# A change to a kernel

A Trainium2 kernel in raw Bass. Each change is traced through the code before it is run; then its result is given, and at the end why.

## The inputs

From the reference program:

~~~python
D_MODEL = 1024
BATCH = 1
SEQ = 1024
DEPTH = 1
DEC_BATCH = 1
DEC_SEQ = 256
PAST_LEN = 128
F32 = jnp.float32
HEAD_DIM = 64
MIX_WIDTH = D_MODEL
N_HEADS_A = MIX_WIDTH // (2 * HEAD_DIM)
WIDTH_A = N_HEADS_A * HEAD_DIM
N_HEADS_B = MIX_WIDTH // (2 * HEAD_DIM)
N_KV_B = N_HEADS_B // 4
WIDTH_B = N_HEADS_B * HEAD_DIM
KV_WIDTH_B = N_KV_B * HEAD_DIM
IN_COLS = 3 * WIDTH_A + WIDTH_B + 2 * KV_WIDTH_B
SPLITS = (WIDTH_A, 2 * WIDTH_A, 3 * WIDTH_A, 3 * WIDTH_A + WIDTH_B, 3 * WIDTH_A + WIDTH_B + KV_WIDTH_B)
DILATED_PATTERNS = ((128, 1), (512, 4), (2048, 16))
ROPE_THETA = 500000.0
ROPE_DIMS_A = HEAD_DIM // 4
AXIAL_THETA = 10000.0
GRID_W = 64
Q_BLOCK = 128
N_GROUPS = 4
EXPERTS_PER_GROUP = 8
N_EXPERTS = N_GROUPS * EXPERTS_PER_GROUP
TOP_K_IN_GROUP = 2
D_EXPERT = D_MODEL // 2
MOE_BLOCK = 128
EPS = 1e-6
NEG = -1e30
kernel_name = 'hybrid_dilated_axial_hmoe_encoder'
_drawn_inputs = setup_inputs
def setup_inputs(seed: int = 0) -> dict:
    key = jax.random.key(seed)
    ks = jax.random.split(key, 26)
    D = D_MODEL
    nrm = jax.random.normal
    return {
        'x_prompt': nrm(ks[0], (BATCH, SEQ, D), F32),
        'x_sample': nrm(ks[1], (DEC_BATCH, DEC_SEQ, D), F32),
        'c_prompt': nrm(ks[2], (BATCH, D), F32),
        'c_sample': nrm(ks[3], (DEC_BATCH, D), F32),
        'ln1_g': 1.0 + 0.05 * nrm(ks[4], (DEPTH, D), F32),
        'ln2_g': 1.0 + 0.05 * nrm(ks[5], (DEPTH, D), F32),
        'w_ada': 0.5 * D ** -0.5 * nrm(ks[6], (DEPTH, D, 6 * D), F32),
        'b_ada': 0.02 * nrm(ks[7], (DEPTH, 6 * D), F32),
        'w_in': D ** -0.5 * nrm(ks[8], (DEPTH, D, IN_COLS), F32),
        'w_out': MIX_WIDTH ** -0.5 * nrm(ks[9], (DEPTH, MIX_WIDTH, D), F32),
        'qn_g': 1.0 + 0.05 * nrm(ks[10], (DEPTH, HEAD_DIM), F32),
        'kn_g': 1.0 + 0.05 * nrm(ks[11], (DEPTH, HEAD_DIM), F32),
        'on_a_g': 1.0 + 0.05 * nrm(ks[12], (DEPTH, WIDTH_A), F32),
        'on_b_g': 1.0 + 0.05 * nrm(ks[13], (DEPTH, WIDTH_B), F32),
        'w_rg': D ** -0.5 * nrm(ks[14], (DEPTH, D, N_GROUPS), F32),
        'b_rg': 0.01 * nrm(ks[15], (DEPTH, N_GROUPS), F32),
        'w_re': D ** -0.5 * nrm(ks[16], (DEPTH, D, N_EXPERTS), F32),
        'b_re': 0.01 * nrm(ks[17], (DEPTH, N_EXPERTS), F32),
        'w1': D ** -0.5 * nrm(ks[18], (DEPTH, N_EXPERTS, D, D_EXPERT), F32),
        'w3': D ** -0.5 * nrm(ks[19], (DEPTH, N_EXPERTS, D, D_EXPERT), F32),
        'w2': D_EXPERT ** -0.5 * nrm(ks[20], (DEPTH, N_EXPERTS, D_EXPERT, D), F32),
        'lnf_g': 1.0 + 0.05 * nrm(ks[21], (D,), F32),
        'w_adaf': 0.5 * D ** -0.5 * nrm(ks[22], (D, 2 * D), F32),
        'b_adaf': 0.02 * nrm(ks[23], (2 * D,), F32),
    }
def setup_inputs(seed=0):
    import zlib
    import numpy as np
    out = dict(_drawn_inputs(seed))
    spreads = {}
    factors = {'ln1_g': 4.974,
     'ln2_g': 3.299,
     'qn_g': 8.0,
     'kn_g': 8.0,
     'on_a_g': 4.43,
     'on_b_g': 4.625,
     'b_rg': 37.895,
     'b_re': 8.0}
    for name, (base, spread) in spreads.items():
        noise = np.random.default_rng([zlib.crc32(name.encode()), seed]).standard_normal(out[name].shape)
        drawn = base * np.exp(spread * noise) if base else spread * noise
        out[name] = jnp.asarray(drawn.astype(out[name].dtype))
    for name, factor in factors.items():
        out[name] = (out[name] * factor).astype(out[name].dtype)
    return out
~~~

## The kernel

This version passes the check below. Parts that the changes do not touch are left out, as marked.

~~~python
from contextlib import ExitStack
import numpy as np
import concourse.bass as bass
from concourse import mybir
F32 = mybir.dt.float32
F32R = mybir.dt.float32r
BF16 = mybir.dt.bfloat16
I32 = mybir.dt.int32
ALU = mybir.AluOpType
ACT = mybir.ActivationFunctionType
AX = mybir.AxisListType
P = 128
D = 1024
KC = D // P
S0, S1 = 1024, 256
T = S0 + S1
NT = T // P
NT0 = S0 // P
HD = 64
NHA = NHB = 8
NKVB = 2
NKH = NHA + NKVB
WA = NHA * HD
IN_COLS = 3 * WA + WA + 2 * NKVB * HD
EPS = 1e-6
NG, EPG, NE, FE = 4, 8, 32, 512
HALF = 512
# ... lines 28 to 31 left out
WIN = 256
NOV = (2 * T) // P - 1
NBLK = NE + NOV
NRAW, NEXTRA = 12, 8
BLOCKS = [(0, 512), (512, 1024), (1024, 1536), (1536, 2048), (2048, 2304)]
class Steps:
    def __init__(self, eng, sem):
        self.eng, self.sem, self.base, self.n = eng, sem, 0, 0
# ... lines 40 to 50 left out
class Memory:
# ... lines 52 to 58 left out
    def sb(self, name, shape, dt=F32):
        return self.ctx.enter_context(self.nc.sbuf_tensor(f"{self.prefix}_{name}", shape, dt))
    def ps(self, name, shape=(P, 512), dt=F32):
        return self.ctx.enter_context(self.nc.psum_tensor(f"{self.prefix}_{name}", list(shape), dt))
    def sem(self, name):
        self.owned.append(self.nc.alloc_semaphore(f"{self.prefix}_{name}"))
        return self.owned[-1]
    def sems(self, name, n):
        return [self.sem(f"{name}{i}") for i in range(n)]
def make_identity(nc, eng, ident, sem):
    eng.memset(ident[:], 0.0).then_inc(sem, 1)
    eng.wait_ge(sem, 1)
# ... lines 71 to 114 stand in the diff
            for v in range(NV):
                pool.dma_start(row[:, v, :], b_ada[v * D:(v + 1) * D].unsqueeze(0).to_broadcast([2, D])).then_inc(bias_loaded[v], 16)
            pool.dma_start(norm_w[:], ln1_g[:].unsqueeze(0).to_broadcast([2, D])).then_inc(norm_w_loaded, 16)
# ... lines 118 to 121 left out
            pool.wait_ge(row_ready, 1)
            pool.dma_start(mods[:, 0, :], row[:, 0, :]).then_inc(row_stored, 16)
            pool.wait_ge(scaled, 1)
            pool.dma_start(mods[:, 1, :], row[:, 1, :]).then_inc(row_stored, 16)
            pool.wait_ge(row_stored, 32)
        @block.scalar
        def _(act):
            act.wait_ge(c_loaded, 16)
# ... lines 130 to 139 stand in the diff
                dve.wait_ge(ring_used, (v + 1) * KC)
                dve.wait_ge(bias_loaded[v], 16)
                dve.tensor_tensor(row[:, v, :], row[:, v, :], pm[v][:], ALU.add).then_inc(row_ready, 1)
            dve.wait_ge(row_ready, 2)
            dve.wait_ge(norm_w_loaded, 16)
            dve.scalar_tensor_tensor(out=row[:, 1, :], in0=row[:, 1, :], scalar=1.0, in1=norm_w[:], op0=ALU.add, op1=ALU.mult
                                     ).then_inc(scaled, 1)
            for n in range(NWC):
# ... lines 148 to 154 stand in the diff
            pe.wait_ge(id_made, 2)
            for k in range(KC):
                mm = pe.transpose(pc[:, 2 * k:2 * k + 2], c_sb[:, k:D:KC], ident[:])
            mm.then_inc(cT_ready, 1)
            pe.wait_ge(cT_copied, 1)
            for n in range(NC):
                v, k = divmod(n, KC)
                pe.wait_ge(ring_loaded[n % NR], 16 * (n // NR + 1))
# ... lines 163 to 166 left out
class First:
    def __init__(self, m):
        self.x, self.rope = m.sb("x", [P, 2, D]), m.sb("rope", [P, 2, 160])
        self.a1, self.sh1, self.gqk = m.sb("a1", [P, D]), m.sb("sh1", [P, D]), m.sb("gqk", [P, 2, HD])
        self.x_loaded, self.rope_loaded = m.sems("x_loaded", 2), m.sems("rope_loaded", 2)
        self.mods_loaded = m.sem("mods_loaded")
    def load_tiles(self, sp, x_all, rope_tab, qn_g, kn_g):
        for t in range(2):
            sp.dma_start(self.x[:, t, :], x_all[t * P:(t + 1) * P, :]).then_inc(self.x_loaded[t], 16)
            sp.dma_start(self.rope[:, t, :], rope_tab[t * P:(t + 1) * P, :]).then_inc(self.rope_loaded[t], 16)
        sp.dma_start(self.gqk[:, 0, :], qn_g[:].unsqueeze(0).to_broadcast([P, HD])).then_inc(self.mods_loaded, 16)
        sp.dma_start(self.gqk[:, 1, :], kn_g[:].unsqueeze(0).to_broadcast([P, HD])).then_inc(self.mods_loaded, 16)
    def load_mods(self, sp, mods, s):
# ... lines 180 to 186 stand in the diff
        x_loaded, rope_loaded, mods_loaded = first.x_loaded, first.rope_loaded, first.mods_loaded
        h = m.sb("h", [P, D])
        hT_hi, hT_lo = m.sb("hT_hi", [P, 2, KC, P], F32R), m.sb("hT_lo", [P, 2, KC, P], F32R)
# ... lines 190 to 196 stand in the diff
        neghalf, eps = m.sb("neghalf", [P, 8]), m.sb("eps", [P, 8])
        tp = m.ps("tp", (P, D))
        pp = [m.ps(f"pp{n}") for n in range(5)]
        names = ("const_made", "ss_ready", "ms_ready", "rstd_ready", "h_mul", "h_ready", "tp_ready",
                 "hi_ready", "hT_ready", "reduced", "ms8_ready", "rs8_ready", "dve_own")
        (const_made, ss_ready, ms_ready, rstd_ready, h_mul, h_ready, tp_ready, hi_ready, hT_ready, reduced,
         ms8_ready, rs8_ready, dve_own) = (m.sem(n) for n in names)
        proj_ready, copied, squared = m.sems("proj_ready", 5), m.sems("copied", 5), m.sems("squared", 5)
        staged, stored = m.sems("staged", 5), m.sems("stored", 5)
        block = ctx.enter_context(nc.Block())
        bank_read = copied[:3] + squared[3:]
        LAST = NT - 1
        PLACE = (slice(0, 512), slice(512, 1024), None, slice(1024, 1536), slice(1536, 1792))
        vectors = [(w_ada, b_ada, v * D, {4: ln2_g}.get(v)) for v in range(2, 6)] + [(w_adaf, b_adaf, 0, None), (w_adaf, b_adaf, D, lnf_g)]
        PARTS = [(v, part) for v in range(len(vectors)) for part in range(D // CW)]
        SCALED = [i for i, (v, _) in enumerate(PARTS) if vectors[v][3] is not None]
        NSLOT = len(PARTS) * KC // KS
        ring = m.sb("ring", [P, NR, KS, CW])
# ... lines 215 to 222 stand in the diff
        def order(last):
            return (3, 4, 0, 1, 2) if last else (0, 1, 2, 3, 4)
        stores = [(q_dram, 0, WA), (k_dram, 0, WA), (v_dram, 0, VA), (q_dram, WA, WA)]
        @block.sync
        def _(sp):
# ... lines 228 to 231 left out
            def load_ring(i):
                part, c = divmod(i, KC // KS)
# ... lines 234 to 239 left out
            def load_bias(i):
                v, part = PARTS[i]
                _, b, c0, norm = vectors[v]
                cols = slice(c0 + part * CW, c0 + (part + 1) * CW)
                if i >= 2:
                    sp.wait_ge(row_stored, 16 * (i - 1))
                sp.dma_start(row[:, i % 2, :], b[cols].unsqueeze(0).to_broadcast([2, CW])).then_inc(bias_loaded[i % 2], 16)
                if i in SCALED:
                    if SCALED.index(i):
                        sp.wait_ge(scaled, SCALED.index(i))
                    sp.dma_start(norm_w[:], norm[part * CW:(part + 1) * CW].unsqueeze(0).to_broadcast([2, CW])).then_inc(norm_w_loaded, 16)
            def store_row(i):
                v, part = PARTS[i]
# ... lines 253 to 259 stand in the diff
            load_bias(0)
            load_bias(1)
            def body(t, b, u, s_next, last):
# ... lines 263 to 266 left out
                if peeled and t == NT0 - 2:
                    sp.wait_ge(h_ready, NT0)
                    first.load_mods(sp, mods, 1)
                for n in order(last):
# ... lines 271 to 277 stand in the diff
                        load_bias(slot // 2 + 1)
                    if n == 4:
                        sp.wait_ge(staged[4], t + 2)
                        sp.dma_start(k_dram[bass.ts(t, P), WA:WA + 128], stage[:, 1536:1664]).then_inc(stored[4], 16)
                        sp.dma_start(v_dram[bass.ts(t, P), VA:VA + 128], stage[:, 1664:1792]).then_inc(stored[4], 16)
# ... lines 283 to 288 left out
                    rows = values[:].rearrange("p h d -> p (h d)") if n == 2 else stage[:, PLACE[n]]
# ... lines 290 to 320 left out
        def _(act):
# ... lines 322 to 332 left out
            def body(t, b, u, s_next, last):
                if not last:
                    square(t + 1, 1 - b, u + b)
                for n in order(last):
                    lo, hi = BLOCKS[n]
                    act.wait_ge(proj_ready[n], t + 1)
                    act.wait_ge(stored[n], (t + 1) * (16 if n < 4 else 32))
                    if n == 2:
                        act.copy(values[:, :, 0:HD], pp[n][:].rearrange("p (h d) -> p h d", d=HD)).then_inc(copied[n], 1)
                    else:
                        act.copy(stage[:, PLACE[n]], pp[n][:, 0:hi - lo]).then_inc(copied[n], 1)
                    if n >= 3:
                        w = (512, 128)[n - 3]
                        act.wait_ge(staged[7 - n], t + 1)
                        act.activation(sq[:, 0:w], pp[n][:, 0:w], ACT.Square, scale=HD ** -0.5).then_inc(squared[n], 1)
                    if n == 2 and not last:
                        split_hi(t + 1, 1 - b)
            for n in range(5):
                act.sem_inc(stored[n], 16 if n < 4 else 32)
            act.sem_inc(staged[4], 1)
            tiles(act, body)
        @block.vector
        def _(dve):
            own = Steps(dve, dve_own)
            def make_h(t, b, u, s):
# ... lines 358 to 362 left out
                dve.tensor_tensor(h[:], h[:], sh1[:], ALU.add).then_inc(h_ready, 1)
            def split_lo(t, b):
                dve.wait_ge(hi_ready, t + 1)
                dve.tensor_tensor(hT_lo[:, b].rearrange("p k t -> p (k t)"), tp[:],
# ... lines 367 to 373 stand in the diff
                dve.wait_ge(staged[(4, 0)[n]], t + 1 + int(last and n == 0))
                dve.wait_ge(rope_loaded[b], (u + 1) * 16)
# ... lines 376 to 379 left out
                dve.tensor_tensor(v[:, :, 0:16], a, c, ALU.add).then_inc(staged[n], 1)
            def norm_b(t, b, u, n, last):
# ... lines 382 to 398 left out
                dve.tensor_tensor(t1[:, 0:W].rearrange("p (h d) -> p h d", d=HD), v3, cos, ALU.mult)
                for c in range(2):
                    step = dve.tensor_tensor(s5[:, :, :, c, :], v5[:, :, :, 1 - c, :],
                                             sin[:, :, c, :].unsqueeze(1).to_broadcast([P, H, 2, 16]), ALU.mult)
                own.did(step)
# ... lines 404 to 415 stand in the diff
            split_lo(0, 0)
            def body(t, b, u, s_next, last):
                if not last:
# ... lines 419 to 426 stand in the diff
                        split_lo(t + 1, 1 - b)
            tiles(dve, body)
        @block.tensor
        def _(pe):
# ... lines 431 to 437 left out
            def modulate(i):
                if i >= NSLOT:
# ... lines 440 to 449 stand in the diff
            for n in range(5):
                pe.sem_inc(bank_read[n], 1)
            def body(t, b, u, s_next, last):
                pe.wait_ge(hT_ready, t + 1)
                for n in order(last):
                    lo, hi = BLOCKS[n]
                    pe.wait_ge(bank_read[n], t + 1)
                    for k in range(KC):
                        for a, w in ((hT_hi, w_hi), (hT_hi, w_lo), (hT_lo, w_hi)):
                            mm = pe.matmul(pp[n][:, 0:hi - lo], a[:, b, k, :], w[:, k, lo:hi],
                                           start=(k == 0 and w is w_hi and a is hT_hi),
                                           stop=(k == KC - 1 and a is hT_lo))
                    mm.then_inc(proj_ready[n], 1)
                    if n == 2 and not last:
                        transposes(t + 1)
                    modulate(5 * t + order(last).index(n))
            tiles(pe, body)
def stage_dilated(nc, kT_b, kL_b, v2_b, parts_b, qT_b, ident_f, ident, fold, q_dram, k_dram, v_dram, count_tab, branches, y_dram):
    near_dram, far_dram = branches
    HP, STEPS = NHA // 2, NT0 + 1
    LAST = NHA * STEPS
    PAD = 64
    KW = PAD + S0 + PAD + S1
    SAMPLE = PAD + S0 + PAD
    NGR = STEPS
    with ExitStack() as ctx:
# ... lines 476 to 495 left out
        q_loaded, k_loaded, stored = m.sems("q_loaded", HP), m.sems("k_loaded", HP), m.sems("stored", 2)
# ... lines 497 to 499 left out
        TURNS_B = [(0, "k", 0), (0, "k", 4), (0, "low", 0), (0, "low", 4), (0, "q", 0), (1, "k", 0), (1, "k", 4), (1, "low", 0),
# ... lines 501 to 506 left out
        def _(sp):
            def load_heads(hp):
                cols = slice(hp * P, (hp + 1) * P)
# ... lines 510 to 707 left out
        def _(pe):
# ... lines 709 to 738 left out
            def scores(n):
# ... lines 740 to 745 left out
                for x in range(2):
                    if i == NT0:
                        rows, keys = slice(S0 + x * P, S0 + (x + 1) * P), slice(SAMPLE, SAMPLE + WIN)
                    elif x == 0:
                        rows, keys = slice(i * P, (i + 1) * P), slice(i * P, i * P + WIN)
                    else:
                        g, c = divmod(i, 4)
                        rows, keys = slice(g * 512 + c, (g + 1) * 512, 4), slice(PAD + c, PAD + S0, 4)
# ... lines 754 to 764 left out
            def values(n):
# ... lines 766 to 789 left out
            for n in range(LAST):
# ... lines 791 to 800 left out
                if n:
                    values(n - 1)
            values(LAST - 1)
# ... lines 804 to 816 stand in the diff
        parts, qT = (parts0, m.sb("parts", [P, NHB, 2, HD], F32R)), (qT0, m.sb("qT", [P, G, P], F32R))
        s, prob = m.sb("s", [P, 2, S0]), m.sb("prob", [P, 2, S0])
        p_hi, p_lo = m.sb("p_hi", [P, 2, NT0, G, P], F32R), m.sb("p_lo", [P, 2, NT0, G, P], F32R)
        oT = m.sb("oT", [P, 2, G, P])
        neg_max, den, rden = m.sb("neg_max", [P, 2, G]), m.sb("den", [P, 4, G]), m.sb("rden", [P, 2, G])
# ... lines 822 to 829 left out
        ot, gp = m.ps("ot"), m.ps("gp")
        names = ("consts", "mso_ready", "rso_ready", "normed", "q_hi", "q_lo", "used", "qT_kept", "scores_ready", "masked", "exped",
                 "pv_ready", "oT_kept", "rden_ready", "o_ready", "gapped", "weighted", "summed", "rsum_ready", "merged", "lowest")
        (consts, mso_ready, rso_ready, normed, q_hi, q_lo, used, qT_kept, scores_ready, masked, exped, pv_ready, oT_kept, rden_ready,
         o_ready, gapped, weighted, summed, rsum_ready, merged, lowest) = (m.sem(n) for n in names)
        tp_ready, hi_kept, lo_kept = m.sems("tp_ready", 2), m.sems("hi_kept", 2), m.sems("lo_kept", 2)
        q_loaded, stored, joined, parts_loaded = (m.sems("q_loaded", 2), m.sems("stored", 2), m.sems("joined", 2),
                                                  m.sems("parts_loaded", 2))
# ... lines 838 to 844 stand in the diff
        TURN = {(kind, u): i for i, (_, kind, u) in enumerate(SHARED)}
        def shared_at(n):
            return [(kind, u) for at, kind, u in SHARED if at == n]
        def halves(dst, u, hh, half):
            c = NT0 // 2
            if hh is not None:
                return dst[:, u % 2, half * c:(half + 1) * c, hh, :], tp[half][:].rearrange("p (c t) -> p c t", t=P)
            return (dst[:, u % 2, 0:2, 2 * half:2 * half + 2, :], tp[half][:].rearrange("p (h c t) -> p c h t", h=2, t=P))
# ... lines 853 to 863 stand in the diff
            for t in range(NT):
                if t + 2 < NT:
                    sp.wait_ge(q_lo, max(t, 1))
                    load_q(t + 2)
                if t + 1 < NT:
                    if t >= 1:
# ... lines 870 to 878 stand in the diff
        @block.gpsimd
        def _(pool):
            pool.memset(zero[:], 0.0).then_inc(consts, 1)
            pool.memset(neghalf[:], -0.5).then_inc(consts, 1)
            def split_q(t):
                pool.wait_ge(q_loaded[t % 2], 16 * ((t - 1) // 2 + 1 if t % 2 else t // 2))
                v = q[:, t % 2, :].rearrange("p (h d) -> p h d", d=HD)
                if t >= 2:
                    pool.wait_ge(used, TURN["q", 2 * (t - 2) + 1] + 1)
                pool.tensor_copy(parts[t % 2][:, :, 0, :], v).then_inc(q_hi, 1)
                pool.wait_ge(q_hi, t)
# ... lines 890 to 900 stand in the diff
                pool.wait_ge(rsum_ready, t + 1)
                if t >= 2:
                    pool.wait_ge(joined[b], 16 * (t // 2))
                pool.tensor_tensor(o[:, b, 0, :].rearrange("p (h d) -> p h d", d=HD), near[:, b, :, 0:HD],
                                   rsum[:].unsqueeze(2).to_broadcast([P, NHA, HD]), ALU.mult).then_inc(merged, 1)
            def norm_o(t, g):
# ... lines 907 to 909 left out
                pool.wait_ge(rso_ready, n)
# ... lines 911 to 923 stand in the diff
        def _(act):
            def exp(n):
                u, hh = STEPS[n]
# ... lines 927 to 938 left out
            def keep_hi(n):
                u, hh = STEPS[n]
                for half in range(2):
                    act.wait_ge(tp_ready[half], n + 1)
                    if hh in (0, None) and u >= 2 and half == 0:
                        act.wait_ge(pv_ready, u - 1)
                    act.copy(*halves(p_hi, u, hh, half)).then_inc(hi_kept[half], 1)
            def keep_q(n):
                for kind, u in shared_at(n):
                    if kind != "fold":
# ... lines 949 to 967 stand in the diff
            def mask(n):
                u, hh = STEPS[n]
# ... lines 970 to 978 left out
            def keep_lo(n):
                u, hh = STEPS[n]
                for half in range(2):
                    dve.wait_ge(hi_kept[half], n + 1)
# ... lines 983 to 993 stand in the diff
                dve.wait_ge(exped, END_OF[u])
                dve.reciprocal(rden[:, u % 2, :], den[:, u % 4, :]).then_inc(rden_ready, 1)
            def take_o(u):
                t, kv = UNITS[u]
                dve.wait_ge(used, TURN["fold", u] + 1)
                dve.wait_ge(rden_ready, u + 1)
                if t >= 2:
                    dve.wait_ge(stored[t % 2], 16 * (t // 2))
                dve.tensor_tensor(o[:, t % 2, 1, kv * G * HD:(kv + 1) * G * HD].rearrange("p (h d) -> p h d", d=HD),
                                  gp[:, 0:G * HD].rearrange("p (h d) -> p h d", d=HD),
# ... lines 1004 to 1022 stand in the diff
            def squares(t, g):
                n = 2 * t + g
                if g == 0:
                    dve.wait_ge(merged, t + 1)
                else:
                    dve.wait_ge(o_ready, 2 * (t + 1))
                if n:
                    dve.wait_ge(mso_ready, n)
                if n >= 2:
                    dve.wait_ge(rso_ready, n - 1)
                dve.tensor_tensor_reduce(osq[:], o[:, t % 2, g, :], o[:, t % 2, g, :], 1.0 / WA, EPS, ALU.mult, ALU.add, mso[:, g:g + 1]
                                         ).then_inc(mso_ready, 1)
            mask(0)
            mask(1)
            for n in range(LAST):
# ... lines 1038 to 1045 stand in the diff
                        take_o(w)
                        if w % 2:
                            squares(w // 2, 1)
                if u % 2 == 1 and hh == 3:
                    squares(u // 2, 0)
                if END_OF[u] == n + 1:
                    rden_of(u)
                if u % 2 == 0 and hh == 1:
# ... lines 1054 to 1067 stand in the diff
        def _(pe):
            def scores(n):
                u, hh = STEPS[n]
                t, kv = UNITS[u]
                if u and FIRST_OF[u] == n:
# ... lines 1073 to 1095 left out
            def values(u, part, of):
# ... lines 1097 to 1103 left out
                lo, hi = part * n_ch // of, (part + 1) * n_ch // of
# ... lines 1105 to 1111 left out
            def use(kind, u):
                i = TURN[kind, u]
                if i:
                    _, before, w = SHARED[i - 1]
# ... lines 1116 to 1153 left out
        w_hi, w_lo = m.sb("w_hi", [P, KC, D], F32R), m.sb("w_lo", [P, KC, D], F32R)
        wraw, o, x = ring[:, 0:KC, :], ring[:, KC:KC + 2, :], ring[:, KC + 2:KC + 4, :]
# ... lines 1156 to 1160 left out
        sq, h2T = m.sb("sq", [P, D]), m.sb("h2T", [P, KC, P])
# ... lines 1162 to 1174 left out
        raw_loaded, o_loaded, x_loaded = m.sems("raw_loaded", KC), m.sems("o_loaded", 2), m.sems("x_loaded", 2)
# ... lines 1176 to 1351 left out
def stage_route(nc, extra, extra_loaded, w2, w3, logits, gates, slots, tokens, overflow):
    NCH, CONSTS = 2, 12
# ... lines 1354 to 1374 left out
        before = m.sb("before", [P, NT + 1, NE], BF16)
# ... lines 1376 to 1380 left out
        slot = m.sb("slot", [P, NCH, NT])
        pp = m.ps("pp", (P, (NT + 1) * NE))
# ... lines 1383 to 1520 left out
def stage_experts(nc, raw, raw_loaded, extra, extra_loaded, tokens, h2_dram, w1, w3, w2, y_dram):
    FC = FE // P
    CH, NSPL = D, 6
    with ExitStack() as ctx:
        m = Memory(nc, ctx, "exp")
        w_hi, w_lo = m.sb("w_hi", [P, NSPL, CH], F32R), m.sb("w_lo", [P, NSPL, CH], F32R)
        rows = m.sb("rows", [P, 2], I32)
# ... lines 1528 to 1534 left out
        py, txp = m.ps("py", (P, D)), m.ps("txp", (P, D))
# ... lines 1536 to 1771 left out
        rows = m.sb("rows", [P, 1], I32)
# ... lines 1773 to 1776 left out
        py, txp = m.ps("py", (P, D)), m.ps("txp", (P, D))
# ... lines 1778 to 1860 left out
def stage_combine(nc, gates, slots, x1, y_dram, mods, out):
    NY, NM, AHEAD = 3, 3, 4
# ... lines 1863 to 1866 left out
        ys, sq, res = m.sb("ys", [P, NY, D + 1]), m.sb("sq", [P, D + 1]), m.sb("res", [P, 2, D])
        ms, rstd, neghalf = m.sb("ms", [P, 2]), m.sb("rstd", [P, 2]), m.sb("neghalf", [P, 1])
        rows = m.sb("rows", [P, NT, 2], I32)
# ... lines 1870 to 1872 left out
        (eps_made, id_made, rows_ready, gate_ready, mixed, gated, x2_ready, ms_ready, rstd_ready, scaled, res_ready) = (m.sem(n) for n in names)
        y_loaded = m.sems("y_loaded", NT)
        stored, g2_loaded, last_loaded = m.sems("stored", 2), m.sems("g2_loaded", 2), m.sems("last_loaded", 2)
# ... lines 1876 to 1971 left out
def hybrid_encoder_kernel(nc, x_all, c_all, ln1_g, ln2_g, w_ada, b_ada, w_in, w_out, qn_g, kn_g, on_a_g, on_b_g,
# ... lines 1973 to 1976 left out
    q, k, v = scratch("q", (T, WA + NHB * HD)), scratch("k", (T, NKH * HD)), scratch("v", (T, VA + NKVB * HD))
    branches = scratch("near", (T, NHA, BW)), scratch("far", (S0, NHA, BW))
    o, h2 = scratch("o", (T, D)), scratch("h2", (T, D))
    y = scratch("y", (NBLK * P, D))
# ... lines 1981 to 1987 stand in the diff
        m = Memory(nc, ctx, "kv")
        kT, kL, v2 = m.sb("kT", [P, NKVB, T], F32R), m.sb("kL", [P, NKVB, T], F32R), m.sb("v2", [P, NT, NKVB, 2, HD], F32R)
        partsB, qTB = m.sb("parts", [P, NHB, 2, HD], F32R), m.sb("qT", [P, NHB // NKVB, P], F32R)
        ident_f, ident, fold = m.sb("ident_f", [P, P]), m.sb("ident", [P, P], F32R), m.sb("fold", [P, HD])
        stage_dilated(nc, kT, kL, v2, partsB, qTB, ident_f, ident, fold, q, k, v, count_tab, branches, y)
        stage_grouped(nc, kT, kL, v2, partsB, qTB, ident_f, ident, fold, q, branches, o)
    with ExitStack() as ctx:
# ... lines 1995 to 1999 left out
        with ExitStack() as ring_ctx:
            ring = Memory(nc, ring_ctx, "ring")
            raw, raw_loaded = ring.sb("raw", [P, NRAW, D]), ring.sems("raw_loaded", NRAW)
# ... lines 2003 to 2016 left out
    for S in (S0, S1):
# ... lines 2018 to 2023 left out
def count_table():
# ... lines 2025 to 2027 left out
    key, row = np.arange(WIN)[None, :], np.arange(P)[:, None]
# ... lines 2029 to 2056 left out
~~~

## The check

Each version is built for the chip and then run in the instruction-level simulator with its race detector on. The run must end, and the outputs must be finite and agree with the reference within bounds. A version can fail by a data race, a semaphore race, a deadlock, NaN or inf, wrong values, a read of memory that it has not written, or a refusal by the build. The simulator fills memory that was never written with NaN and refuses most reads of bytes that still belong to an earlier tile.

## Change 1, to the kernel above

~~~diff
--- before.py
+++ after.py
@@ -71,44 +71,39 @@
     eng.affine_select(out=ident[:], in_=ident[:], compare_op=ALU.not_equal, fill=1.0, base=0,
                       pattern=[[-1, P]], channel_multiplier=1).then_inc(sem, 1)
 def stage_modulation(nc, w_hi, w_lo, cT, first, x_all, c_all, w_ada, b_ada, ln1_g, w_in, rope_tab, qn_g, kn_g, mods):
-    NR, NW = 3, 3
+    NR = 10
     WHALF = IN_COLS // 2
     NV, NC, NWC = 2, 2 * KC, 2 * KC
     with ExitStack() as ctx:
         m = Memory(nc, ctx, "mod")
-        ring = m.sb("ring", [P, NR, D])
-        wraw = m.sb("wraw", [P, NW, WHALF])
-        c_sb = m.sb("c", [2, D])
+        ring = m.sb("ring", [P, NR, WHALF])
+        c_sb, norm_w, row = first.sh1[0:2, :], first.a1[0:2, :], first.x[0:2]
         ident = m.sb("ident", [2, 2])
-        norm_w, row = m.sb("norm_w", [2, D]), m.sb("row", [2, NV, D])
         pc = m.ps("pc")
         pm = [m.ps(f"pm{i}", [2, D]) for i in range(2)]
         names = ("c_loaded", "silued", "id_made", "cT_ready", "cT_copied", "ring_used", "hi_ready", "lo_ready", "row_ready",
                  "scaled", "norm_w_loaded", "row_stored", "pad_made")
         (c_loaded, silued, id_made, cT_ready, cT_copied, ring_used, hi_ready, lo_ready, row_ready,
          scaled, norm_w_loaded, row_stored, pad_made) = (m.sem(n) for n in names)
-        ring_loaded, raw_loaded = m.sems("ring_loaded", NR), m.sems("raw_loaded", NW)
+        ring_loaded = m.sems("ring_loaded", NR)
         bias_loaded = m.sems("bias_loaded", 2)
         block = ctx.enter_context(nc.Block())
         @block.sync
         def _(sp):
             sp.dma_start(c_sb[:], c_all).then_inc(c_loaded, 16)
-            for n in range(NC):
-                v, k = divmod(n, KC)
+            for n in range(NC + NWC):
                 if n >= NR:
-                    sp.wait_ge(ring_used, n - NR + 1)
-                sp.dma_start(ring[:, n % NR, :], w_ada.rearrange("(p k) n -> p k n", k=KC)[:, k, v * D:(v + 1) * D]
+                    if n - NR < NC:
+                        sp.wait_ge(ring_used, n - NR + 1)
+                    else:
+                        sp.wait_ge(lo_ready, n - NR - NC + 1)
+                k, v = (n % KC, n // KC) if n < NC else divmod(n - NC, 2)
+                w, width = (w_ada, D) if n < NC else (w_in, WHALF)
+                sp.dma_start(ring[:, n % NR, 0:width], w.rearrange("(p k) n -> p k n", k=KC)[:, k, v * width:(v + 1) * width]
                              ).then_inc(ring_loaded[n % NR], 16)
-            for n in range(NWC):
-                k, half = divmod(n, 2)
-                if n >= NW:
-                    sp.wait_ge(lo_ready, n - NW + 1)
-                sp.dma_start(wraw[:, n % NW, :], w_in.rearrange("(p k) n -> p k n", k=KC)[:, k, half * WHALF:(half + 1) * WHALF]
-                             ).then_inc(raw_loaded[n % NW], 16)
-                if n == NW:
+                if n == NC + NWC - 6:
+                    sp.wait_ge(row_stored, 32)
                     first.load_tiles(sp, x_all, rope_tab, qn_g, kn_g)
-                if n == NWC - 3:
-                    sp.wait_ge(row_stored, 32)
                     first.load_mods(sp, mods, 0)
         @block.gpsimd
         def _(pool):
@@ -130,10 +125,13 @@
             act.activation(c_sb[:], c_sb[:], ACT.Silu).then_inc(silued, 1)
             for n in range(NWC):
                 k, half = divmod(n, 2)
-                act.wait_ge(raw_loaded[n % NW], 16 * (n // NW + 1))
-                act.copy(w_hi[:, k, half * WHALF:(half + 1) * WHALF], wraw[:, n % NW, :]).then_inc(hi_ready, 1)
+                i = NC + n
+                act.wait_ge(ring_loaded[i % NR], 16 * (i // NR + 1))
+                act.copy(w_hi[:, k, half * WHALF:(half + 1) * WHALF], ring[:, i % NR, :]).then_inc(hi_ready, 1)
         @block.vector
         def _(dve):
+            dve.memset(cT[:], 0.0).then_inc(pad_made, 1)
+            dve.wait_ge(pad_made, 1)
             dve.wait_ge(cT_ready, 1)
             dve.tensor_copy(cT[:, 0:2 * KC], pc[:, 0:2 * KC]).then_inc(cT_copied, 1)
             for v in range(NV):
@@ -148,7 +146,7 @@
                 k, half = divmod(n, 2)
                 cols = slice(half * WHALF, (half + 1) * WHALF)
                 dve.wait_ge(hi_ready, n + 1)
-                dve.tensor_tensor(w_lo[:, k, cols], wraw[:, n % NW, :], w_hi[:, k, cols].bitcast(F32), ALU.subtract).then_inc(lo_ready, 1)
+                dve.tensor_tensor(w_lo[:, k, cols], ring[:, (NC + n) % NR, :], w_hi[:, k, cols].bitcast(F32), ALU.subtract).then_inc(lo_ready, 1)
         @block.tensor
         def _(pe):
             pe.wait_ge(silued, 1)
@@ -180,7 +178,7 @@
         sp.dma_start(self.sh1[:], mods[s, 0, :].unsqueeze(0).to_broadcast([P, D])).then_inc(self.mods_loaded, 16)
         sp.dma_start(self.a1[:], mods[s, 1, :].unsqueeze(0).to_broadcast([P, D])).then_inc(self.mods_loaded, 16)
 def stage_projection(nc, w_hi, w_lo, cT, first, x_all, mods, rope_tab, w_ada, b_ada, w_adaf, b_adaf, ln2_g, lnf_g, q_dram, k_dram, v_dram):
-    CW, KS, NR, LAG = 256, 4, 2, 0
+    CW, KS, NR = 256, 4, 2
     with ExitStack() as ctx:
         m = Memory(nc, ctx, "prj")
         x, rope, a1, sh1, gqk = first.x, first.rope, first.a1, first.sh1, first.gqk
@@ -190,7 +188,6 @@
         stage = m.sb("stage", [P, IN_COLS - WA])
         values = m.sb("values", [P, NHA, VW])
         sq, t1 = m.sb("sq", [P, 512]), m.sb("t1", [P, 512])
-        t1b = m.sb("t1b", [P, 128])
         ident = m.sb("ident", [P, P])
         ss, ms, rstd = m.sb("ss", [P, 2]), m.sb("ms", [P, 2]), m.sb("rstd", [P, 2])
         ss8, ms8, rs8 = m.sb("ss8", [P, 8]), m.sb("ms8", [P, 8]), m.sb("rs8", [P, 8])
@@ -215,8 +212,10 @@
         row, norm_w = m.sb("row", [2, 2, CW]), m.sb("norm_w", [2, CW])
         pm = m.ps("pm", (P, HALF))
         ring_loaded, bias_loaded = m.sems("ring_loaded", NR), m.sems("bias_loaded", 2)
-        ring_used, row_ready, scaled, norm_w_loaded, row_stored = (
-            m.sem(n) for n in ("ring_used", "row_ready", "scaled", "norm_w_loaded", "row_stored"))
+        ring_used, scaled, norm_w_loaded, row_stored = (
+            m.sem(n) for n in ("ring_used", "scaled", "norm_w_loaded", "row_stored"))
+        moved = m.sb("moved", [2, CW])
+        group_added, group_moved = m.sem("group_added"), m.sem("group_moved")
         def tiles(eng, body):
             for t in range(NT):
                 body(t, t % 2, t // 2, int(t + 1 >= NT0), t == LAST)
@@ -253,7 +252,7 @@
                 if i in SCALED:
                     sp.wait_ge(scaled, SCALED.index(i) + 1)
                 else:
-                    sp.wait_ge(row_ready, i + 1)
+                    sp.wait_ge(group_added, KS * (i + 1))
                 sp.dma_start(mods[:, 2 + v, part * CW:(part + 1) * CW], row[:, i % 2, :]).then_inc(row_stored, 16)
             for i in range(NR):
                 load_ring(i)
@@ -271,7 +270,7 @@
                     slot = 5 * t + order(last).index(n) + NR
                     if slot < NSLOT:
                         load_ring(slot)
-                    slot -= NR + LAG
+                    slot -= NR
                     if slot >= 2 and slot % 2 == 0 and slot <= NSLOT:
                         store_row(slot // 2 - 1)
                     if slot >= 2 and slot % 2 == 1 and slot // 2 + 1 < len(PARTS):
@@ -367,7 +366,7 @@
                                   hT_hi[:, b].rearrange("p k t -> p (k t)").bitcast(F32), ALU.subtract).then_inc(hT_ready, 1)
             def rope_a(t, b, u, n, last):
                 v = stage[:, PLACE[n]].rearrange("p (h d) -> p h d", d=HD)
-                a, c = (z[:, 0:128].rearrange("p (h d) -> p h d", d=16) for z in (t1, t1b))
+                a, c = (z[:, 0:128].rearrange("p (h d) -> p h d", d=16) for z in (t1, t1[:, 128:256]))
                 cos = rope[:, b, 0:16].unsqueeze(1).to_broadcast([P, 8, 16])
                 sin = rope[:, b, 16:32].unsqueeze(1).to_broadcast([P, 8, 16])
                 dve.wait_ge(copied[n], t + 2)
@@ -404,12 +403,18 @@
                 own.wait()
                 dve.tensor_tensor(v, t1[:, 0:W], sq[:, 0:W], ALU.add).then_inc(staged[n], 1)
             def take_row(i):
+                part = i % 2 * CW
                 dve.wait_ge(ring_used, (i + 1) * KC // KS)
                 dve.wait_ge(bias_loaded[i % 2], 16 * (i // 2 + 1))
                 r = row[:, i % 2, :]
-                dve.tensor_tensor(r, r, pm[0:2, 0:CW], ALU.add).then_inc(row_ready, 1)
+                dve.tensor_tensor(r, r, pm[0:2, part:part + CW], ALU.add).then_inc(group_added, 1)
+                for j in range(1, KS):
+                    dve.wait_ge(group_added, KS * i + j)
+                    dve.tensor_copy(moved[:], pm[32 * j:32 * j + 2, part:part + CW]).then_inc(group_moved, 1)
+                    dve.wait_ge(group_moved, (KS - 1) * i + j)
+                    dve.tensor_tensor(r, r, moved[:], ALU.add).then_inc(group_added, 1)
                 if i in SCALED:
-                    dve.wait_ge(row_ready, i + 1)
+                    dve.wait_ge(group_added, KS * (i + 1))
                     dve.wait_ge(norm_w_loaded, 16 * (SCALED.index(i) + 1))
                     dve.scalar_tensor_tensor(out=r, in0=r, scalar=1.0, in1=norm_w[:], op0=ALU.add, op1=ALU.mult).then_inc(scaled, 1)
             make_h(0, 0, 0, 0)
@@ -419,8 +424,8 @@
                     make_h(t + 1, 1 - b, u + b, s_next)
                 for n in order(last):
                     slot = 5 * t + order(last).index(n)
-                    if slot and slot % (KC // KS) == 0 and slot <= NSLOT:
-                        take_row(slot * KS // KC - 1)
+                    if slot and slot % 2 == 0 and slot <= NSLOT:
+                        take_row(slot // 2 - 1)
                     if n != 2:
                         (norm_b if n >= 3 else rope_a)(t, b, u, n, last)
                     elif not last:
@@ -440,10 +445,12 @@
                     return
                 part, c = divmod(i, KC // KS)
                 pe.wait_ge(ring_loaded[i % NR], 16 * (i // NR + 1))
-                if part and c == 0:
-                    pe.wait_ge(row_ready, part)
+                if part >= 2 and c == 0:
+                    pe.wait_ge(group_added, KS * (part - 1))
+                cols = slice(part % 2 * CW, (part % 2 + 1) * CW)
                 for k in range(KS):
-                    mm = pe.matmul(pm[0:2, 0:CW], cT[:, 2 * (c * KS + k):2 * (c * KS + k) + 2], ring[:, i % NR, k, :], start=(c + k == 0), stop=(c * KS + k == KC - 1))
+                    j = 2 * (c * KS + k)
+                    mm = pe.matmul(pm[32 * k:32 * k + 32, cols], cT[:, j:j + 32], ring[:, i % NR, k, :], start=(c == 0), stop=(c == 1))
                 mm.then_inc(ring_used, 1)
             pe.wait_ge(const_made, 2)
             transposes(0)
@@ -804,13 +811,19 @@
 def stage_grouped(nc, kT, kL, v2, parts0, qT0, ident_f, ident, fold, q_dram, branches, o_dram):
     near_dram, far_dram = branches
     G = NHB // NKVB
+    TILES = (0, 1, 2, NT0, 3, 4, NT0 + 1, 5, 6, 7)
+    MAIN = [tile < NT0 for tile in TILES]
     UNITS = [(t, kv) for t in range(NT) for kv in range(NKVB)]
-    STEPS = [(u, hh) for u, (t, _) in enumerate(UNITS) for hh in (range(G) if t < NT0 else (None,))]
+    STEPS = [(u, hh) for u, (t, _) in enumerate(UNITS) for hh in (range(G) if MAIN[t] else (None,))]
     LAST, NU = len(STEPS), len(UNITS)
     FIRST_OF = {u: min(n for n, (w, _) in enumerate(STEPS) if w == u) for u in range(NU)}
     END_OF = {u: max(n for n, (w, _) in enumerate(STEPS) if w == u) + 1 for u in range(NU)}
     def chunks(u):
-        return (NT0, 0) if UNITS[u][0] < NT0 else (2, NT0)
+        return (NT0, 0) if MAIN[UNITS[u][0]] else (2, NT0)
+    def before(t):
+        return sum(MAIN[:t])
+    def branch_loads(t):
+        return sum(32 if MAIN[i] else 16 for i in range(t % 2, t + 1, 2))
     with ExitStack() as ctx:
         m = Memory(nc, ctx, "gqa")
         q = m.sb("q", [P, 2, WA])
@@ -838,7 +851,7 @@
         block = ctx.enter_context(nc.Block())
         SHARED = []
         for n, (u, hh) in enumerate(STEPS):
-            if hh in (0, None) and u >= 2:
+            if hh in (2, None) and u >= 2:
                 SHARED.append((n, "fold", u - 2))
             SHARED += [(n, "q", w) for w in range(1, NU) if FIRST_OF[w] - 3 == n]
         SHARED += [(LAST, "fold", NU - 2), (LAST + 1, "fold", NU - 1)]
@@ -853,11 +866,11 @@
         @block.sync
         def _(sp):
             def load_q(t):
-                sp.dma_start(q[:, t % 2, :], q_dram[t * P:(t + 1) * P, WA:2 * WA]).then_inc(q_loaded[t % 2], 16)
+                sp.dma_start(q[:, t % 2, :], q_dram[TILES[t] * P:(TILES[t] + 1) * P, WA:2 * WA]).then_inc(q_loaded[t % 2], 16)
             def load_branches(t):
-                rows = slice(t * P, (t + 1) * P)
+                rows = slice(TILES[t] * P, (TILES[t] + 1) * P)
                 sp.dma_start(near[:, t % 2], near_dram[rows]).then_inc(parts_loaded[t % 2], 16)
-                if t < NT0:
+                if MAIN[t]:
                     sp.dma_start(far[:, t % 2], far_dram[rows]).then_inc(parts_loaded[t % 2], 16)
             load_q(1)
             load_branches(0)
@@ -870,9 +883,9 @@
                         sp.wait_ge(merged, t)
                     load_branches(t + 1)
                 sp.wait_ge(normed, 2 * t + 1)
-                sp.dma_start(o_dram[t * P:(t + 1) * P, 0:WA], o[:, t % 2, 0, :]).then_inc(joined[t % 2], 16)
+                sp.dma_start(o_dram[TILES[t] * P:(TILES[t] + 1) * P, 0:WA], o[:, t % 2, 0, :]).then_inc(joined[t % 2], 16)
                 sp.wait_ge(normed, 2 * t + 2)
-                sp.dma_start(o_dram[t * P:(t + 1) * P, WA:2 * WA], o[:, t % 2, 1, :]).then_inc(stored[t % 2], 16)
+                sp.dma_start(o_dram[TILES[t] * P:(TILES[t] + 1) * P, WA:2 * WA], o[:, t % 2, 1, :]).then_inc(stored[t % 2], 16)
             for b in range(2):
                 sp.wait_ge(stored[b], 16 * (NT // 2))
                 sp.wait_ge(joined[b], 16 * (NT // 2))
@@ -890,11 +903,11 @@
                 pool.tensor_tensor(parts[t % 2][:, :, 1, :], v, parts[t % 2][:, :, 0, :].bitcast(F32), ALU.subtract).then_inc(q_lo, 1)
             def join(t):
                 b = t % 2
-                pool.wait_ge(weighted, t + 1)
+                pool.wait_ge(weighted, before(t) + 1)
                 pool.tensor_tensor(near[:, b, :, 0:VW], near[:, b, :, 0:VW], weight[:, 0, :].unsqueeze(2).to_broadcast([P, NHA, VW]), ALU.mult)
                 pool.tensor_tensor(far[:, b, :, 0:VW], far[:, b, :, 0:VW], weight[:, 1, :].unsqueeze(2).to_broadcast([P, NHA, VW]), ALU.mult
                                    ).then_inc(summed, 1)
-                pool.wait_ge(summed, 2 * t + 1)
+                pool.wait_ge(summed, 2 * before(t) + 1)
                 pool.tensor_tensor(near[:, b, :, 0:VW], near[:, b, :, 0:VW], far[:, b, :, 0:VW], ALU.add).then_inc(summed, 1)
             def divide(t):
                 b = t % 2
@@ -911,13 +924,15 @@
                 pool.tensor_scalar(o[:, t % 2, g, :], o[:, t % 2, g, :], rso[:, g:g + 1], None, ALU.mult).then_inc(normed, 1)
             pool.wait_ge(consts, 2)
             for t in range(NT):
-                if t + 1 < NT:
+                if t + 1 < NT and MAIN[t]:
                     split_q(t + 1)
-                if t < NT0:
+                if MAIN[t]:
                     join(t)
                 if t:
                     norm_o(t - 1, 1)
                 divide(t)
+                if t + 2 < NT and not MAIN[t + 1]:
+                    split_q(t + 2)
                 norm_o(t, 0)
             norm_o(NT - 1, 1)
         @block.scalar
@@ -949,19 +964,28 @@
                         act.wait_ge(used, TURN[kind, u] + 1)
                         act.copy(qT[u % 2][:].rearrange("p h t -> p (h t)"), gp[:]).then_inc(qT_kept, 1)
             def weigh(t):
-                act.wait_ge(gapped, t + 1)
+                act.wait_ge(gapped, before(t) + 1)
                 if t:
-                    act.wait_ge(summed, 2 * t - 1)
+                    act.wait_ge(summed, 2 * before(t) - 1)
                 act.activation(weight[:], gap[:], ACT.Exp).then_inc(weighted, 1)
+            def keep_oT(u):
+                act.wait_ge(pv_ready, u + 1)
+                if u >= 2:
+                    act.wait_ge(used, TURN["fold", u - 2] + 1)
+                act.copy(oT[:, u % 2].rearrange("p h t -> p (h t)"), ot[:]).then_inc(oT_kept, 1)
             exp(0)
             for n in range(LAST):
                 u, hh = STEPS[n]
+                if FIRST_OF[u] == n and u >= 2:
+                    keep_oT(u - 2)
                 if n + 1 < LAST:
                     exp(n + 1)
                 keep_hi(n)
                 keep_q(n)
                 if u % 2 == 0 and hh == 2:
                     weigh(u // 2)
+            keep_oT(NU - 2)
+            keep_oT(NU - 1)
         @block.vector
         def _(dve):
             dve.wait_ge(consts, 2)
@@ -983,11 +1007,6 @@
                     lo, src = halves(p_lo, u, hh, half)
                     hi, _ = halves(p_hi, u, hh, half)
                     dve.tensor_tensor(lo, src, hi.bitcast(F32), ALU.subtract).then_inc(lo_kept[half], 1)
-            def keep_oT(u):
-                dve.wait_ge(pv_ready, u + 1)
-                if u >= 2:
-                    dve.wait_ge(used, TURN["fold", u - 2] + 1)
-                dve.tensor_copy(oT[:, u % 2].rearrange("p h t -> p (h t)"), ot[:]).then_inc(oT_kept, 1)
             def rden_of(u):
                 if u >= 2:
                     dve.wait_ge(o_ready, u - 1)
@@ -1004,19 +1023,19 @@
                                   rden[:, u % 2, :].unsqueeze(2).to_broadcast([P, G, HD]), ALU.mult).then_inc(o_ready, 1)
             def gaps(t):
                 b = t % 2
-                dve.wait_ge(parts_loaded[b], 32 * (t // 2 + 1))
+                dve.wait_ge(parts_loaded[b], branch_loads(t))
                 if t:
-                    dve.wait_ge(weighted, t)
+                    dve.wait_ge(weighted, before(t))
                 dve.tensor_tensor(low[:], near[:, b, :, HD + 1], far[:, b, :, HD + 1], ALU.min).then_inc(lowest, 1)
-                dve.wait_ge(lowest, t + 1)
+                dve.wait_ge(lowest, before(t) + 1)
                 dve.tensor_tensor(gap[:, 0, :], low[:], near[:, b, :, HD + 1], ALU.subtract)
                 dve.tensor_tensor(gap[:, 1, :], low[:], far[:, b, :, HD + 1], ALU.subtract).then_inc(gapped, 1)
             def sums(t):
                 b = t % 2
-                if t < NT0:
-                    dve.wait_ge(summed, 2 * t + 2)
+                if MAIN[t]:
+                    dve.wait_ge(summed, 2 * before(t) + 2)
                 else:
-                    dve.wait_ge(parts_loaded[b], 32 * (NT0 // 2) + 16)
+                    dve.wait_ge(parts_loaded[b], branch_loads(t))
                 if t:
                     dve.wait_ge(merged, t)
                 dve.reciprocal(rsum[:], near[:, b, :, HD]).then_inc(rsum_ready, 1)
@@ -1038,8 +1057,6 @@
                 u, hh = STEPS[n]
                 if n + 2 < LAST:
                     mask(n + 2)
-                if FIRST_OF[u] == n and u >= 2:
-                    keep_oT(u - 2)
                 keep_lo(n)
                 for kind, w in shared_at(n):
                     if kind == "fold":
@@ -1054,14 +1071,10 @@
                     gaps(u // 2)
                 if u % 2 == 1 and hh == 1:
                     sums(u // 2)
-                if u == 2 * NT0 + 1:
-                    sums(NT0)
-                    squares(NT0, 0)
-            keep_oT(NU - 2)
+                if hh is None and u % 2:
+                    sums(u // 2)
+                    squares(u // 2, 0)
             take_o(NU - 2)
-            sums(NT - 1)
-            keep_oT(NU - 1)
-            squares(NT - 1, 0)
             take_o(NU - 1)
             squares(NT - 1, 1)
         @block.tensor
@@ -1981,7 +1994,7 @@
     with ExitStack() as ctx:
         m = Memory(nc, ctx, "in")
         w_hi, w_lo = m.sb("w_hi", [P, KC, IN_COLS], F32R), m.sb("w_lo", [P, KC, IN_COLS], F32R)
-        cT, first = m.sb("cT", [P, 2 * KC + 0]), First(m)
+        cT, first = m.sb("cT", [P, 2 * KC + 32]), First(m)
         stage_modulation(nc, w_hi, w_lo, cT, first, x_all, c_all, w_ada, b_ada, ln1_g, w_in, rope_tab, qn_g, kn_g, mods)
         stage_projection(nc, w_hi, w_lo, cT, first, x_all, mods, rope_tab, w_ada, b_ada, w_adaf, b_adaf, ln2_g, lnf_g, q, k, v)
     with ExitStack() as ctx:
~~~

### Trace

1. Hunks in order.
   - `stage_modulation`: one `ring` of 10 slots of 1152 floats replaces `ring` and `wraw`. `c_sb`, `norm_w` and `row` become views of `first.sh1`, `first.a1` and `first.x`. `cT` is zeroed first.
   - `stage_projection`: `LAG`, `t1b` and `row_ready` go; `moved`, `group_added` and `group_moved` come. `modulate` writes four partition groups of `pm` in alternating column halves. `take_row` adds the four groups.
   - `stage_grouped`: `TILES` interleaves the sample tiles, and `MAIN`, `before` and `branch_loads` replace counts in t. The fold turn moves to hh 2, `keep_oT` moves to ACT, and the `split_q` order changes.
   - The top level widens `cT` to 48 columns.

2. Space, modulation.
   - Weights 2*8*2304*4 = 147456; `First` 8192+1280+4096+4096+512 = 18176; `cT` 192; ring 10*1152*4 = 46080.
   - The sum is 211904, and `ident` adds at most 32. The usable size is about 208 KiB, so it fits.

3. Space, projection.
   - Base 165824, `h` 4096, the hT pair 16384, `stage` 7168, `values` about 2112, `sq` and `t1` 4096, `ident` 512, small tiles about 260, ring 8192, `row` 2048, `norm_w` 1024, `moved` 1024.
   - The total is about 212740, still under the usable size of about 212800. The exact VW is left out, but the columns used put it near 65.

4. Does the ring recycle too early?
   - n=10 waits `ring_used` 1; n=25 waits 16; n=26 waits `lo_ready` 1, the last reader of slot 6, which held n=16; n=31 waits 6.
   - ACT at n=0 uses i=16, slot 6, and waits 16*(1+1) = 32, the second load there. At n=15, i=31, slot 1, it waits 64, the fourth load.
   - DVE subtracts from the same index. The order holds.

5. Are the aliases overwritten live?
   - At n=26 SP waits `row_stored` 32 before `load_tiles` and `load_mods`.
   - The second store waits `scaled`, hence both rows, the matmuls, the transposes of `c_sb` and the `norm_w` read. Both store DMAs are complete at 32.
   - That wait needs only loads 0 to 15, already issued, so no cycle arises.

6. Is the padding of `cT` defined?
   - The largest j is 14, so columns 14 to 45 are read out of 48.
   - `dve.memset(cT[:], 0.0)` writes them all, and `pad_made` orders the copy after it.

7. Accumulation in `pm`.
   - Group k starts at c=0 and ends at c=1 in its own quadrant, with a 32-wide output at partition 32k.
   - `start` of part p+1 clears the bits over the whole bank in that quadrant, but part p is finished by then in PE order. The Trainium skill's page on PSUM says bits are cleared and data kept, so the old half stays readable.

8. `take_row` counts.
   - i=0: the first add gives `group_added` 1; j=1 waits 1, moves, waits `group_moved` 1, adds to 2; j=3 ends at 4.
   - i=5: it starts at 20, j=1 waits 21 and `group_moved` 16, and it ends at 24. `store_row` waits KS*(i+1) = 24.
   - `moved` is rewritten only after its last add. These counts close.

9. Can PE write `pm` while DVE reads it?
   - `pm = m.ps("pm", (P, HALF))` is 512 floats, exactly one bank, so both column halves lie in that bank.
   - Old code waited `row_ready` for part; new code has `if part >= 2 and c == 0: pe.wait_ge(group_added, KS * (part - 1))`.
   - Part 1 waits for nothing from `take_row(0)`. Part 2 waits 4, meaning `take_row(0)` done, while `take_row(1)` may still read columns 256:512. Part 23 waits 88, which leaves `take_row(22)` open.

10. Does another wait order part 1 after `take_row(0)`?
   - DVE runs `take_row(0)` at slot 2 of tile 0, once `ring_used` is 2. PE runs `modulate(2)` after block 2 of tile 0.
   - PE waits there: `hT_ready` 1, `bank_read[2]` 1 (the initial increment), `ring_loaded[0]` 32. The ring slot is refilled once its matmuls have read it, which says nothing of DVE; the lines inside `load_ring` are left out.
   - A middle case, tile 3, slot 16, `take_row(7)` against part 8: `bank_read` asks only for tile 2 readers, and `hT_ready` for a `split_lo` made in tile 2. `group_added` asks 28, that is `take_row(6)`.
   - Nothing printed places DVE's reads of part 7 before PE's write of part 8.

11. Do disjoint columns or quadrants save this?
   - DVE reads partitions 0:2, 32:34, 64:66 and 96:98; PE writes all four quadrants.
   - The same PSUM page says TensorE writing and VectorE reading one bank and quadrant together collide even at disjoint columns, with no arbitration. The order must therefore be by bank, and the printed wait is by half.
   - PE runs 24 projection matmuls before each `modulate`, which often separates them in time, but DVE may lag behind `make_h` and the rope work.

12. `t1[:, 128:256]`: the two rope products use disjoint 128-column ranges, and `norm_b` uses `t1` on the same engine, as it did for the first range. The change adds no cross-engine reader.

13. Grouped counts.
   - MAIN is T,T,T,F,T,T,F,T,T,T. `branch_loads(3)` = 32+16 = 48 and `branch_loads(4)` = 96, matching the DMAs.
   - `before(4)` = 3: `weighted` 4, `summed` 7 then 8. `weigh(4)` waits `summed` 5. All match.

14. Grouped order at the first sample tile.
   - Unit 6 is step 24, unit 7 step 25, unit 8 starts at 26. Turn q,8 is at step 23 and needs `split_q(4)`.
   - Pool at t=2 does `norm_o(1,1)`, fed by fold 3 at step 22, then `divide(2)`, then `split_q(4)`. Its `load_q(4)` follows `normed` 4. No cycle appears.
   - At step 25 DVE does `take_o(5)`, `squares(2,1)`, `sums(3)`, `squares(3,0)`. The last waits `merged` 4, which pool reaches after `norm_o(2,1)`.
   - All of `split_q` 1 to 9 occur once, in order.

15. `keep_oT` on ACT waits `pv_ready` and fold u-2, then copies `ot`. For unit 5 at step 25 fold 3 was at step 22. The tail copies 18 and 19 without needing the tail's own `take_o` calls. `values` with n_ch=2 and of=4 would give empty parts; its deciding lines are left out.

16. Weighing. The least certain layout is the projection total, which fits. The grouped reorder closes by its counts. The one access with no closing wait is PE's write of part p+1 in the bank of `pm` against DVE's reads of part p. It is unordered on every build, although actual overlap depends on timing. The forecast is a PSUM bank conflict there.

Verdict before the run: it fails with a data race (chance of passing: 42 in 100).

### Result

The version failed with a data race.

~~~text
PsumBankConflict: PSUM bank conflict (core 0): PE WRITE(prj_pm) and the earlier DVE READ(prj_pm) both use PSUM bank 7, partitions 0-31, and nothing orders them: the earlier instruction is DVE instruction #35 and engine PE is only synchronized with DVE instructions through #26.
Prior Instruction I-1072 : DVE TensorTensor wait:S[prj_bias_loaded0]>=16 out=[dt.float32@prj_row_set:[[512, 2], [1, 256]]] in=[dt.float32@prj_row_set:[[512, 2], [1, 256]], dt.float32@prj_pm_set:[[512, 2], [1, 256]]] op=AluOpType.add  update:S[prj_group_added]++1
Current Instruction I-2030 :  PE Matmult wait:S[prj_ring_loaded0]>=32 out=[dt.float32@prj_pm_set+256:[[512, 32], [1, 256]]] in=[dt.float32@prj_ring_set:[[2048, 128], [1, 256]], dt.float32@in_cT_set:[[48, 128], [1, 32]]] start_tensor_calc=True stop_tensor_calc=False tile_size=(128, 32) tile_position=(0, 0) 
~~~

## Trying a fix

Steps 9 to 11 found it. The PE write at `prj_pm+256` (I-2030) is part 1; DVE #35 (I-1072) is `take_row(0)`'s first read, and PE knows DVE only through #26. The repair must order every part, both halves sharing bank 7: wait for `KS * part`.

~~~diff
--- before.py
+++ after.py
@@ -446,6 +446,6 @@
                 part, c = divmod(i, KC // KS)
                 pe.wait_ge(ring_loaded[i % NR], 16 * (i // NR + 1))
-                if part >= 2 and c == 0:
-                    pe.wait_ge(group_added, KS * (part - 1))
+                if part and c == 0:
+                    pe.wait_ge(group_added, KS * part)
                 cols = slice(part % 2 * CW, (part % 2 + 1) * CW)
                 for k in range(KS):
~~~

Count `KS * part` is the fourth add of `take_row(part - 1)`, which follows all its reads of `pm`. That row needs only `ring_used` 2 * part, already issued by PE, and its bias, so the wait closes no cycle, as with the earlier `row_ready`. Later increments of `group_added` follow this wait. No space changes. The remaining risk is a fault in `stage_grouped`, hidden so far behind the stopped projection. Chance of passing: 86 in 100.

The patched version passed the check.

The pass confirms that waiting for `KS * part` orders each read of `pm` before the next part's writes; it cures the fault, though it was not run on a chip. `stage_grouped` passed too. The patch gives up PE filling one half while DVE reads the other; separate banks would need one freed, as `tp`, `pp` and `pm` fill eight. "That row needs only `ring_used` 2 * part": DVE must also finish its own earlier waits.

## Why change 1 failed

The deciding rule is in the message and on the Trainium skill's PSUM page: the bank and quadrant count, not the columns. `pm` is 512 floats, one 2 KiB bank. The earlier kernel waited `row_ready` for `part`, which ordered every reader before the next part.

A chip is harmed when the accesses overlap: that page gives `PSUM_COLLISION`, status 1004 and mostly wrong read data.

The trace in hindsight. The forecast was right. Steps 9 to 11 decided it, and they hold: the wait by column half, the missing order for part 1 and the bank rule. Recounted: 24 parts, part 23 waits 88, part 8 waits 28, and `take_row(5)` ends at 24. Step 3 used about 2112 bytes for `values` with VW left out; the program reaching the simulator settles that it fits. Step 15's remark on `values` rested on left-out lines, and step 10 could not see inside `load_ring`. Its list of PE's waits also leaves out `transposes(1)`, which PE runs before `modulate(2)` and whose lines are left out; the message shows that nothing there orders the read. The trace named no second fault, and none showed.

To carry over. When an accumulator is double-buffered by column halves and the writer's wait is relaxed by one part, check whether both halves share a PSUM bank and quadrant; if they do, the other engine's reads of the neighbouring half still need an order.
